# A change to a kernel

A Trainium2 kernel in Tile. Each change is traced through the code before it is run; then its result is given, and at the end why.

## The inputs

From the reference program:

~~~python
D_MODEL = 1024
BATCH = 1
SEQ = 1024
DEPTH = 1
DEC_BATCH = 8
DEC_SEQ = 4
PAST_LEN = 8192
PAGE_SIZE = 128
LRU_BW = 128
D_RNN = (4 * D_MODEL // 3) // LRU_BW * LRU_BW
LRU_BLOCKS = D_RNN // LRU_BW
CONV_W = 4
LRU_C = 8.0
GLA_HEADS = 4
GLA_DK_TOTAL = D_MODEL // 2
GLA_DV_TOTAL = D_MODEL
GLA_DK = GLA_DK_TOTAL // GLA_HEADS
GLA_DV = GLA_DV_TOTAL // GLA_HEADS
GLA_RANK = 16
GLA_TAU = 16.0
GLA_CHUNK = 16
D_FF = ((8 * D_MODEL // 3 + 255) // 256) * 256
EPS = 1e-6
IN_SIZES = (D_RNN, D_RNN, GLA_DK_TOTAL, GLA_DK_TOTAL, GLA_DV_TOTAL, GLA_DV_TOTAL, GLA_RANK, D_MODEL, D_MODEL)
N_IN = sum(IN_SIZES)
kernel_name = "hybrid_rglru_gla_adaln_decode_step"
_drawn_inputs = setup_inputs
def setup_inputs(seed: int = 0) -> dict:
    key = jax.random.key(seed)
    ks = jax.random.split(key, 32)
    nrm = jax.random.normal
    D = D_MODEL
    u = jax.random.uniform(ks[20], (DEPTH, D_RNN), minval=0.9, maxval=0.999)
    s = u ** (1.0 / LRU_C)
    lru_lambda = jnp.log(s) - jnp.log1p(-s)
    return {
        "x_prompt": nrm(ks[0], (BATCH, SEQ, D)),
        "x_sample": nrm(ks[1], (DEC_BATCH, DEC_SEQ, D)),
        "c_prompt": nrm(ks[2], (BATCH, D)),
        "c_sample": nrm(ks[3], (DEC_BATCH, D)),
        "state_conv": nrm(ks[4], (DEPTH, DEC_BATCH, CONV_W - 1, D_RNN)) * 0.5,
        "state_lru": nrm(ks[5], (DEPTH, DEC_BATCH, D_RNN)) * 0.5,
        "state_gla": nrm(ks[6], (DEPTH, DEC_BATCH, GLA_HEADS, GLA_DK, GLA_DV)) * 0.3,
        "norm1_g": 1.0 + 0.05 * nrm(ks[7], (DEPTH, D)),
        "norm2_g": 1.0 + 0.05 * nrm(ks[8], (DEPTH, D)),
        "ada_w": nrm(ks[9], (DEPTH, D, 6 * D)) * (0.3 * D ** -0.5),
        "ada_b": 0.05 * nrm(ks[10], (DEPTH, 6 * D)),
        "w_in": nrm(ks[11], (DEPTH, D, N_IN)) * D ** -0.5,
        "conv_w": nrm(ks[12], (DEPTH, CONV_W, D_RNN)) * CONV_W ** -0.5,
        "conv_b": 0.02 * nrm(ks[13], (DEPTH, D_RNN)),
        "lru_wa": nrm(ks[14], (DEPTH, LRU_BLOCKS, LRU_BW, LRU_BW)) * LRU_BW ** -0.5,
        "lru_ba": 0.02 * nrm(ks[15], (DEPTH, D_RNN)),
        "lru_wx": nrm(ks[16], (DEPTH, LRU_BLOCKS, LRU_BW, LRU_BW)) * LRU_BW ** -0.5,
        "lru_bx": 0.02 * nrm(ks[17], (DEPTH, D_RNN)),
        "lru_lambda": lru_lambda,
        "gla_wa2": nrm(ks[18], (DEPTH, GLA_RANK, GLA_DK_TOTAL)) * GLA_RANK ** -0.5,
        "gla_ba": 1.0 + 0.1 * nrm(ks[19], (DEPTH, GLA_DK_TOTAL)),
        "gla_norm_g": 1.0 + 0.05 * nrm(ks[21], (DEPTH, GLA_DV_TOTAL)),
        "proj_a": nrm(ks[22], (DEPTH, D_RNN, D)) * D_RNN ** -0.5,
        "proj_b": nrm(ks[23], (DEPTH, GLA_DV_TOTAL, D)) * GLA_DV_TOTAL ** -0.5,
        "w_out": nrm(ks[24], (DEPTH, D, D)) * D ** -0.5,
        "ffn_w1": nrm(ks[25], (DEPTH, D, 2 * D_FF)) * D ** -0.5,
        "ffn_w2": nrm(ks[26], (DEPTH, D_FF, D)) * D_FF ** -0.5,
        "final_g": 1.0 + 0.05 * nrm(ks[27], (D,)),
    }
def setup_inputs(seed=0):
    import zlib
    import numpy as np
    out = dict(_drawn_inputs(seed))
    spreads = {}
    factors = {'norm2_g': 6.706, 'lru_ba': 8.0, 'lru_bx': 7.561, 'gla_norm_g': 8.0}
    for name, (base, spread) in spreads.items():
        noise = np.random.default_rng([zlib.crc32(name.encode()), seed]).standard_normal(out[name].shape)
        drawn = base * np.exp(spread * noise) if base else spread * noise
        out[name] = __import__('jax').numpy.asarray(drawn.astype(out[name].dtype))
    for name, factor in factors.items():
        out[name] = (out[name] * factor).astype(out[name].dtype)
    return out
~~~

## The kernel

This version passes the check below. Parts that the changes do not touch are left out, as marked.

~~~python
from contextlib import ExitStack
import concourse.bass as bass
import concourse.tile as tile
from concourse import mybir
from concourse._compat import with_exitstack
F32 = mybir.dt.float32
F32R = mybir.dt.float32r
I32 = mybir.dt.int32
AF = mybir.ActivationFunctionType
OP = mybir.AluOpType
AX = mybir.AxisListType
PSUM = bass.MemoryType.PSUM
P = 128
D = 1024
KD = 8
NR = 10
NH = 4
NF = 22
NB = 8
TS = 4
HP = 512
NS = NB * TS
WID = (HP, HP + NS)
CHUNKS = ([(0, HP)], [(0, 272), (272, 272)])
LEVELS = (64, 32, 16, 8, 4, 2, 1)
EPS = 1e-6
EARLY = 4
AHEAD = 70
GSPLIT = (6, 5)
V_N1, V_N2, V_ADAB, V_CW, V_CB = 0, 8, 16, 64, 104
V_BA, V_BX, V_LAM, V_GBA, V_GN, V_FG = 114, 124, 134, 144, 148, 156
V_TOT = 164
T_UX, T_UG, T_Q, T_K, T_V, T_R, T_GA, T_GB = 0, 10, 20, 24, 28, 36, 44, 52
def bc(ap, shape):
    return ap.to_broadcast(shape)
def at(t, off, *dims):
    one = t[:, off:off + 1]
    return bass.AP(one.tensor, one.offset, [list(one.ap[0])] + [list(d) for d in dims])
@with_exitstack
def hybrid_layer(ctx, tc, I, O):
    nc = tc.nc
    pe, act, dve, pool, sp = nc.tensor, nc.scalar, nc.vector, nc.gpsimd, nc.sync
    def traced():
        return nc.cur_bb.bb.instructions
    def as_written(begin, engines):
        order = mybir.DependencyInfo(mybir.DependencyClass.NoSync, mybir.DependencyReason.DATA)
        for e in engines:
            mine = [i for i in list(traced())[begin:] if i.engine == e]
            for a, b in zip(mine, mine[1:]):
                tc.add_manual_dep(b, a.name, order, reason="as written")
    cp = ctx.enter_context(tc.tile_pool(name="cp", bufs=1))
    wp = ctx.enter_context(tc.tile_pool(name="wp", bufs=3))
    hp = ctx.enter_context(tc.tile_pool(name="hp", bufs=8))
    sbig = ctx.enter_context(tc.tile_pool(name="sbig", bufs=17))
    xp = ctx.enter_context(tc.tile_pool(name="xp", bufs=8))
    tp = ctx.enter_context(tc.tile_pool(name="tp", bufs=6))
    axp = ctx.enter_context(tc.tile_pool(name="axp", bufs=2, space=PSUM))
    def S(name, dt=F32):
        return sbig.tile([P, 2 * 544], dt, tag="S", name=name)
    def T(name, w=544):
        return tp.tile([P, w], F32, tag="t", name=name)
    def ACC(name):
        return tp.tile([P, 544], F32, tag="acc", name="acc" + name, bufs=2)
    mmp = ExitStack()
    mmk = [0, None]
    def mm_pool(banks):
        mmp.close()
        mmk[:] = banks, mmp.enter_context(tc.tile_pool(name=f"mm{banks}", bufs=6 // banks, space=PSUM))
    def mm(name):
        return mmk[1].tile([P, mmk[0], 512], F32, tag="mm", name=name)
    def ax(name):
        return axp.tile([P, 512], F32, tag="ax", name=name)
    ct = cp.tile([P, KD, 9], F32, name="ct")
    sp.dma_start(ct, I["cT"])
    vec = cp.tile([P, V_TOT], F32, name="vec")
    sp.dma_start(vec, I["vec"])
    ident = cp.tile([P, P], F32, name="ident")
    pool.dma_start(ident, I["ident"])
    lmask = cp.tile([P, 5, P], F32, name="lmask")
    bmask = cp.tile([P, NB], F32, name="bmask")
    hlru0 = cp.tile([P, NR, NB], F32, name="hlru0")
    sconv = cp.tile([P, NR, NB, 3], F32, name="sconv")
    def load_later():
        for t, src in (lmask, "lmask"), (bmask, "bmask"), (hlru0, "slru"), (sconv, "sconv"):
            sp.dma_start(t, I[src])
    wa2 = cp.tile([P, NH, P], F32R, name="wa2")
    ones = cp.tile([P, 1], F32, name="ones")
    pool.memset(ones, 1.0)
    eps = cp.tile([P, 1], F32, name="eps")
    pool.memset(eps, EPS)
    root = cp.tile([P, 1], F32, name="root")
    nvec = cp.tile([P, 2 * KD], F32, name="nvec")
    dve.tensor_scalar_mul(nvec, vec[:, V_N1:V_N1 + 2 * KD], -0.5 / D)
    fgw = cp.tile([P, KD], F32, name="fgw")
    rmask = cp.tile([P, 576], F32, name="rmask")
# ... lines 96 to 98 left out
    hist = cp.tile([P, NR, 3], F32, name="hist")
    pool.memset(hist, 0.0)
    hlast = cp.tile([P, NR], F32, name="hlast")
    sfin = cp.tile([P, NH, 256], F32, name="sfin")
    tails = cp.tile([P, NR, 36], F32, name="tails")
    mod = cp.tile([P, 48, 9], F32, name="mod")
    gains = cp.tile([P, 4, KD, 9], F32, name="gains")
    shd = cp.tile([P, 2, KD, NB], F32, name="shd")
    def load_raw(src, n, name):
        raw = wp.tile([P, 1024], F32, tag="raw", name=name + "_raw")
        sp.dma_start(raw[:, :n], src)
        return raw
    def load_w(src, n, name):
        return split_w(load_raw(src, n, name), n, name)
    def split_w(raw, n, name):
        hl = wp.tile([P, 2, 1024], F32R, tag="hl", name=name + "_hl", bufs=3)
        with tc.high_priority(AHEAD):
            act.activation(hl[:, 0, :n], raw[:, :n], AF.Copy)
            dve.tensor_sub(hl[:, 1, :n], raw[:, :n], hl[:, 0, :n].bitcast(F32))
        return hl
    held = {}
    def load_kept(key, src, n, name, last):
        if key in held:
            return held.pop(key)
        hl = load_w(src, n, name)
        if last:
            held[key] = hl
        return hl
    def split_apart(raw, n, name):
        hi, lo = S(name + "_hi", F32R), S(name + "_lo", F32R)
        act.activation(hi[:, :n], raw, AF.Copy)
        dve.tensor_sub(lo[:, :n], raw, hi[:, :n].bitcast(F32))
        return Apart(hi, lo)
    class Apart:
        def __init__(s, *of):
            s.of = of
        def __getitem__(s, at):
            rows, u, cols = at
            return s.of[u][rows, cols]
    def w_in_tile(t, name):
        return load_w(I["w_in"][t], 1024, name)
    def split(dst, src, n):
        act.activation(dst[:, 0:n], src, AF.Copy)
        dve.tensor_sub(dst[:, n:2 * n], src, dst[:, 0:n].bitcast(F32))
    cth = cp.tile([P, KD, 32], F32, name="cth")
    dve.memset(cth, 0.0)
    act.activation(cth[:, :, 0:9], ct, AF.Tanh, scale=0.5)
    dve.scalar_tensor_tensor(cth[:, :, 0:9], cth[:, :, 0:9], 1.0, ct, op0=OP.add, op1=OP.mult)
    def groups(t, n):
        return t.rearrange("p (j g m) -> p j m g", g=4, m=32)[:, :, 0:n, :]
    def ada_load(cc, k):
        raw = S(f"ada{cc}{k}")
        sp.dma_start(raw[:, :1024], I["ada_w"][cc, k])
        return raw
    def ada_loads(cc):
        return [ada_load(cc, k) for k in range(4)]
    def ada_mul(cc, ps, k, raw):
        c = 256 * (k // 2)
        for g in range(4):
            pe.matmul(ps[32 * g:32 * g + 32, c:c + 256], cth[:, 4 * (k % 2) + g, :], raw[:, g * 256:(g + 1) * 256],
                      start=(k % 2 == 0), stop=(k % 2 == 1), skip_group_check=True)
    def ada_row(cc, ps):
        row = T(f"adar{cc}")
        act.activation(row[:, :512], ps, AF.Copy)
        return row
    def ada_turn(cc, row):
        tps = ax(f"adat{cc}")
        for i in range(4):
            pe.transpose(tps[:, i * P:(i + 1) * P], row[:, i * P:(i + 1) * P], ident)
        mo = mod[:, 4 * cc:4 * cc + 4, :]
        dve.tensor_reduce(mo, groups(tps, 9), axis=AX.X, op=OP.add)
        dve.scalar_tensor_tensor(mo, mo, 0.5, bc(vec[:, V_ADAB + 4 * cc:V_ADAB + 4 * cc + 4].unsqueeze(2), [P, 4, 9]),
                                 op0=OP.mult, op1=OP.add)
        ada_derive(cc, mo)
    def ada_chunk(cc):
        ps = ax(f"adaps{cc}")
        for k in range(4):
            ada_mul(cc, ps, k, ada_load(cc, k))
            yield 0.5
        yield 0.0
        ada_turn(cc, ada_row(cc, ps))
        yield 0.5
    def ada_all(cc, raws):
        ps = ax(f"adaps{cc}")
        for k in range(4):
            ada_mul(cc, ps, k, raws[k])
        return ps
    def ada_derive(cc, mo):
        ch, j = cc // 2, 4 * (cc % 2)
        if ch in (1, 4):
            g0 = (V_N1 if ch == 1 else V_N2) + j
            dve.scalar_tensor_tensor(gains[:, ch // 4, j:j + 4, :], mo, 1.0, bc(nvec[:, g0:g0 + 4].unsqueeze(2), [P, 4, 9]),
                                     op0=OP.add, op1=OP.mult)
        if ch in (0, 3):
            sl = shd[:, ch // 3, j:j + 4, :]
            dve.tensor_sub(sl, mo[:, :, 1:9], bc(mo[:, :, 0:1], [P, 4, NB]))
        if ch in (2, 5):
            dve.tensor_scalar_mul(gains[:, 2 if ch == 2 else 3, j:j + 4, :], mo, 0.5)
    def ada_rest():
        for cc in range(4, 12):
            yield from ada_chunk(cc)
    vh = cp.tile([P, 28], F32, name="vh")
    lw = cp.tile([P, 6, NR], F32, name="lw")
    sp4 = cp.tile([P, NR], F32, name="sp4")
    def derive():
        wraw = S("wa2raw")
        w3 = wraw[:, :NH * P].rearrange("p (h m) -> p h m", m=P)
        pool.dma_start(w3, I["wa2"])
        act.activation(wa2, w3, AF.Copy)
        dve.tensor_sub(wa2[96:112], w3[96:112], wa2[96:112].bitcast(F32))
        dve.tensor_scalar_mul(vh[:, 0:20], vec[:, V_BA:V_BA + 20], 0.5)
        dve.tensor_scalar_mul(vh[:, 20:28], vec[:, V_GN:V_GN + 8], -0.25 / 256)
        dve.tensor_scalar_mul(fgw, vec[:, V_FG:V_FG + KD], -0.5 / D)
        lam = vec[:, V_LAM:V_LAM + NR]
        dve.scalar_tensor_tensor(lw[:, 0], lam, -1.0, lam, op0=OP.mult, op1=OP.min)
        act.activation(lw[:, 1], lw[:, 0], AF.Exp)
        dve.tensor_scalar_add(lw[:, 2], lw[:, 1], 2.0)
        dve.reciprocal(lw[:, 2], lw[:, 2])
        dve.tensor_mul(lw[:, 1], lw[:, 1], lw[:, 2])
        dve.tensor_mul(lw[:, 2], lw[:, 1], lw[:, 1])
        dve.memset(lw[:, 3], 1.0 / 17.0)
        for kk in range(7, -1, -1):
            dve.tensor_mul(lw[:, 3], lw[:, 3], lw[:, 2])
            dve.tensor_scalar_add(lw[:, 3], lw[:, 3], 1.0 / (2 * kk + 1))
        dve.tensor_mul(lw[:, 3], lw[:, 3], lw[:, 1])
        dve.tensor_scalar(lw[:, 4], lam, -1.0, 0.0, op0=OP.mult, op1=OP.max)
        dve.scalar_tensor_tensor(lw[:, 5], lw[:, 3], 2.0, lw[:, 4], op0=OP.mult, op1=OP.add)
        dve.tensor_scalar_mul(sp4, lw[:, 5], -4.0)
    def sums(acc, w, name):
        pieces = [(ax("nps" + name)[:, :min(w, HP)], 0, min(w, HP))]
        if w > HP:
            pieces.append((ax("npt" + name)[:, :w - HP], HP, w))
        for ps, lo, hi in pieces:
            for i, a in enumerate(acc):
                pe.matmul(ps, bc(ones, [P, P]), a[:, lo:hi], start=(i == 0), stop=(i == len(acc) - 1))
        return pieces
    def root_of(pieces, w, n, name):
        y, t = T("ry" + name), T("rt" + name)
        for ps, lo, hi in pieces:
            act.activation(y[:, lo:hi], ps, AF.Abs_reciprocal_sqrt, scale=1.0 / n, bias=eps)
        act.activation(t[:, :w], y[:, :w], AF.Square)
        for ps, lo, hi in pieces:
            dve.scalar_tensor_tensor(t[:, lo:hi], ps, n * EPS, t[:, lo:hi], op0=OP.add, op1=OP.mult)
        dve.scalar_tensor_tensor(t[:, :w], t[:, :w], -3.0 * n, y[:, :w], op0=OP.add, op1=OP.mult)
        return t
    def drain(g):
        for _ in g:
            pass
    def chain(*gs):
        for g in gs:
            yield from g
    def weave(g, extra, n):
        for w in g:
            yield w + sum(next(extra, 0.0) for _ in range(n))
    def side(g, extra):
        for w in g:
            next(extra, None)
            yield w
        yield from extra
    def mix(main, fill):
        credit = 0.0
        for want in main:
            credit = min(credit, 3.0) - want
            while credit < 0:
                got = next(fill, None)
                if got is None:
                    break
                credit += got
    def in_time(t, u):
        return t[:, :HP].rearrange("p (m u n) -> p m u n", u=2, n=P)[:, :, u, :]
    class Half:
        def __init__(s, hf):
            s.hf, s.N = hf, WID[hf]
            s.n = "ab"[hf]
            s.whole = (0, s.N, None, None)
            s.parts = [(0, 256, 0, 0), (256, 256, 0, 256)] if hf == 0 else [(0, 272, 0, 0), (272, 272, 1, 0)]
            s.tiled = None if hf == 0 else [(0, 256, 0, 0), (256, 288, 1, 0)]
            s.adas = ada_rest() if hf == 0 else iter(())
            s.early = {}
            s.lr_raw = None
        def ada(s, n):
            return sum(next(s.adas, 0.0) for _ in range(n))
        def pv(s, ps):
            return ps[:, 0, :] if s.hf == 0 else ps[:, :, :272]
        def sv(s, t):
            return t if s.hf == 0 else t.rearrange("p (c n) -> p c n", c=2)
        def cols(s, part):
            return slice(part[0], part[0] + part[1])
        def psv(s, ps, part):
            return s.pv(ps) if part[2] is None else ps[:, part[2], part[3]:part[3] + part[1]]
        def gemm(s, ps, hl, nk, rhs, k0=0, first=True, last=True, part=None, hk=0, split=None):
            N = s.N
            if part is None:
                pieces = split or ([(0, HP, 0, 0)] if s.hf == 0 else s.parts)
            else:
                pieces = [part]
            for kt in range(nk):
                x = rhs[k0 + kt]
                wh = hl[:, 0, (hk + kt) * P:(hk + kt + 1) * P]
                wl = hl[:, 1, (hk + kt) * P:(hk + kt + 1) * P]
                st, en = first and kt == 0, last and kt == nk - 1
                for o, w, bank, off in pieces:
                    out = ps[:, bank, off:off + w]
                    pe.matmul(out, wh, x[:, o:o + w], start=st, stop=False)
                    pe.matmul(out, wh, x[:, N + o:N + o + w], start=False, stop=False)
                    pe.matmul(out, wl, x[:, o:o + w], start=False, stop=en)
        def add_sq(s, acc, x, w, i, name, apart=False):
            if i == 0:
                act.activation(acc[0][:, :w], x, AF.Square)
                return
            sq = T("sq" + name)
            act.activation(sq[:, :w], x, AF.Square)
            if i < KD - 1 or not apart:
                dve.tensor_add(acc[0][:, :w], acc[0][:, :w], sq[:, :w])
            else:
                acc.append(sq)
        def norm(s, acc, w, box, name):
            pieces = sums(acc, w, name)
            yield 5
            box.append(root_of(pieces, w, D, name))
            yield 1.5
        def modulate(s, hs, xs, rb, part, kts, gslot, sh0, name):
            N = s.N
            o, w = part[0], part[1]
            for kt in kts:
                xn = T(f"xn{name}{kt}")
                g0 = gains[:, gslot, kt, 0:1]
                if o + w > HP:
                    e = HP - o
                    sv = lambda t: t.rearrange("p (b t) -> p b t", t=TS)
                    xv = sv(xs[kt][:, e:w])
                    fx = cp.tile([P, NB, TS], F32, tag="fx", name=f"fm{name}{kt}", bufs=2)
                    dve.tensor_mul(fx, xv, sv(rb[:, e:w]))
                    dve.tensor_mul(fx, fx, bc(gains[:, gslot, kt, 1:9].unsqueeze(2), [P, NB, TS]))
                dve.scalar_tensor_tensor(xn[:, :w], xs[kt], g0, rb[:, :w], op0=OP.mult, op1=OP.mult)
                if o + w > HP:
                    dve.tensor_add(sv(xn[:, e:w]), fx, bc(shd[:, gslot, kt, :].unsqueeze(2), [P, NB, TS]))
                s.shift(hs, xn, part, kt, sh0, name)
                yield 0.0
        def shift(s, hs, xn, part, kt, sh0, name):
            N = s.N
            o, w = part[0], part[1]
            b0 = mod[:, sh0 + kt, 0:1]
            if len(hs) <= kt:
                hs.append(hp.tile([P, 2 * 544], F32R, tag="h", name=f"h{name}{kt}"))
            h = hs[kt]
            act.activation(h[:, o:o + w], xn[:, :w], AF.Identity, bias=b0)
            dve.scalar_tensor_tensor(h[:, N + o:N + o + w], xn[:, :w], b0, h[:, o:o + w].bitcast(F32),
                                     op0=OP.add, op1=OP.subtract)
        def load_x(s):
            N = s.N
            s.xs = []
            s.acc = [ACC("1" + s.n)]
            for i in range(4):
                xt = S(f"x{s.n}{i}")
                sp.dma_start(xt[:, :2 * N], I["x" + s.n][:, i * 2 * N:(i + 1) * 2 * N])
                s.xs += [xt[:, :N], xt[:, N:2 * N]]
            for kt in range(KD):
                s.add_sq(s.acc, s.xs[kt], N, kt, f"1{s.n}{kt}", s.hf == 0)
        def norm1_sum(s):
            s.rb1 = []
            yield from s.norm(s.acc, s.N, s.rb1, "1" + s.n)
        def norm1(s):
            box = s.rb1
            s.h = []
            for q in range(2):
                yield from s.modulate(s.h, s.xs, box[0], s.whole, range(4 * q, 4 * q + 4), 0, 0, "1" + s.n)
        def scaled(s, kts):
            xns = {}
            for kt in kts:
                xns[kt] = T(f"xn1{s.n}{kt}")
                dve.scalar_tensor_tensor(xns[kt][:, :s.N], s.xs[kt], gains[:, 0, kt, 0:1], s.rb1[0][:, :s.N], op0=OP.mult, op1=OP.mult)
            return xns
        def begin(s):
            begin = len(traced())
            occupy(rmask, 8)
            s.load_x()
            a2, a0 = ada_loads(2), ada_loads(0)
            s.lr_raw = S("lr_raw")[:, :1024]
            sp.dma_start(s.lr_raw, I["w_lr"])
            ts = (T_Q, T_Q + 1, T_K, T_K + 1)
            raws = [load_raw(I["w_in"][t], 1024, f"early{t}") for t in ts[:2]]
            a3, a1 = ada_loads(3), ada_loads(1)
            raws += [load_raw(I["w_in"][t], 1024, f"early{t}") for t in ts[2:]]
            sums = s.norm1_sum()
            next(sums)
            row = ada_row(2, ada_all(2, a2))
            drain(sums)
            ada_turn(2, row)
            xns = s.scaled(range(4))
# ... lines 389 to 394 left out
            s.h = []
            hl, ps = [None] * 4, [mm(f"early{t}") for t in ts]
            def weights(i):
                hl[i] = (split_w if i < 3 else split_apart)(raws[i], 1024, f"early{ts[i]}")
            def part(i, kt):
                s.gemm(ps[i], hl[i], 1, s.h, kt, kt == 0, False, hk=kt)
# ... lines 401 to 420 left out
            for kt in range(4):
                part(3, kt)
            s.early = {t: (ps[i], hl[i]) for i, t in enumerate(ts)}
            for kt in range(4, 8):
                s.shift(s.h, xns[kt], s.whole, kt, 0, "1" + s.n)
            as_written(begin, (mybir.EngineType.PE, mybir.EngineType.Activation, mybir.EngineType.DVE))
        def lr_weights(s):
            n = s.n
            raw = s.lr_raw if s.hf == 0 else load_raw(I["w_lr"], 1024, "lr" + n)
            hl = S("lr_hl" + n, F32R)
            w = s.lr_w = hl[:, :1024].rearrange("p (k m) -> p k m", m=P)
            r3 = raw.rearrange("p (k m) -> p k m", m=P)
            act.activation(hl[:, :1024], raw, AF.Copy)
            dve.tensor_sub(w[:, :, 32:48], r3[:, :, 32:48], w[:, :, 32:48].bitcast(F32))
            s.lr_ps = mm("lrps" + n)
        def lr_part(s, kt):
            ps, w = s.lr_ps, s.lr_w
            for ci, (o, wd) in enumerate(CHUNKS[s.hf]):
                pe.matmul(ps[:, ci, :wd], w[:, kt, :], s.h[kt][:, o:o + wd], start=(kt == 0), stop=False)
                pe.matmul(ps[:, ci, :wd], w[:, kt, :], s.h[kt][:, s.N + o:s.N + o + wd], start=False, stop=(kt == KD - 1))
        def lr(s):
            n = s.n
            if s.hf:
                s.lr_weights()
            for kt in range(4 * (1 - s.hf), KD):
                s.lr_part(kt)
            ps = s.lr_ps
            yield 3.5
            s.lrt = tp.tile([P, 544], F32R, tag="acc", name="lrt" + n, bufs=2)
            act.activation(s.sv(s.lrt[:, :s.N]), s.pv(ps), AF.Copy)
            lo = s.sv(s.lrt[64:80, :s.N])
            dve.tensor_sub(lo, s.pv(ps)[64:80], lo.bitcast(F32))
        def proj_h(s, t, name, split=None):
            if t in s.early:
                ps, hl = s.early.pop(t)
                s.gemm(ps, hl, 4, s.h, 4, False, True, hk=4)
                return ps
            ps = mm(name)
            s.gemm(ps, w_in_tile(t, name), KD, s.h, split=split)
            return ps
        def by_tiles(s, dst, i, ps, func, **kw):
            d = dst[:, :1024].rearrange("p (u n) -> p u n", u=2)[:, :, i * 256:(i + 1) * 256]
            if s.hf == 0:
                act.activation(d, ps[:, 0, :].rearrange("p (u n) -> p u n", u=2), func, **kw)
            else:
                act.activation(d, ps[:, :, :256], func, **kw)
                act.activation(dst[:, 1024 + i * NS:1024 + (i + 1) * NS], ps[:, 1, 256:288], func, **kw)
        def qk(s, pr, box):
            n, N = f"{s.n}{pr}", s.N
            z, q, k = S("z" + n), S("q" + n), S("k" + n)
            for i in range(2):
                ps = s.proj_h(T_Q + 2 * pr + i, f"qps{n}{i}", s.tiled)
                s.by_tiles(q, i, ps, AF.Copy, scale=float(128 ** -0.5))
                yield 5.2
            for i in range(2):
                h = 2 * pr + i
                ps = mm(f"zps{n}{i}")
                for o, w, ci, off in s.tiled or [(0, HP, 0, 0)]:
                    pe.matmul(ps[:, ci, :w], wa2[:, h, :], s.lrt[:, o:o + w], start=True, stop=True)
                s.by_tiles(z, i, ps, AF.Identity, bias=vec[:, V_GBA + h:V_GBA + h + 1])
            yield 1.8
            for i in range(2):
                ps = s.proj_h(T_K + 2 * pr + i, f"kps{n}{i}", s.tiled)
                s.by_tiles(k, i, ps, AF.Copy)
                yield 5.2
            box += [z, q, k]
        def values(s, pr, vts):
            n, N = f"{s.n}{pr}", s.N
# ... lines 489 to 491 left out
            def tp_(i, c, vt, vs, vf):
# ... lines 493 to 497 left out
                if s.hf:
# ... lines 499 to 501 left out
                    vr = tp.tile([P, 4, NS], F32R, tag="vr", name=f"vr{n}{i}{c}", bufs=2)
# ... lines 503 to 524 left out
        def gla(s, pr, z, q, k, vg, vts):
# ... lines 526 to 563 left out
            if s.hf:
                atts = tp.tile([NS, 64], F32, tag="atts", name="atts" + n, bufs=2)
# ... lines 566 to 573 left out
            def keys():
                for i in range(2):
                    tps = ax(f"ktp{n}{i}")
                    for t in range(4):
                        pe.transpose(tps[:, t * P:(t + 1) * P], ke[:, i * 512 + t * P:i * 512 + (t + 1) * P], ident)
                    act.activation(ktt[:, i * 512:(i + 1) * 512], tps, AF.Copy)
            def smp(t, u, b):
                return t[:, 1024:1088].rearrange("p (s two b) -> p s two b", two=2, b=b)[:, :, u, :]
            def keys_at(t, b):
                return at(t, 0, (2 * b, 256 // b), (512 + b, 2), (1, b))
            def queries_at(t, b):
                return at(t, b, (512 - b, 2), (2 * b, 256 // b), (1, b))
            def packed(w, b):
                return at(w, 0, (2 * b, 256 // b), (b, 2), (1, b)), at(w, 512, (256, 2), (b, 256 // b), (1, b))
            def lev_a(li):
# ... lines 589 to 594 left out
                if lim > 1024:
                    mid = bc(smp(b_, 0, b)[:, :, b - 1:b], [P, NS // b, b])
                    dve.tensor_sub(smp(w, 0, b), mid, smp(b_, 0, b))
                    dve.tensor_sub(smp(w, 1, b), smp(b_, 1, b), mid)
                act.activation(w[:, :lim], w[:, :lim], AF.Exp, scale=1.0 / 16)
                return w, b, lim
            def lev_b(w, b, lim):
                wk, wq = packed(w, b)
                dve.tensor_mul(wk, wk, keys_at(k, b))
                dve.tensor_mul(wq, wq, queries_at(q, b))
                if lim > 1024:
                    dve.tensor_mul(smp(w, 0, b), smp(w, 0, b), smp(k, 0, b))
                    dve.tensor_mul(smp(w, 1, b), smp(w, 1, b), smp(q, 1, b))
            def lev_c(li, w, b, lim):
                sps = ax(f"sps{n}{b}")
                if b >= 32:
                    for e in range(4):
                        for r in range(0, P, b):
                            u, g = r // b % 2, e * 64 // b + r // (2 * b)
                            pe.matmul(sps[r:r + b, e * b:(e + 1) * b], w[:, e * P + r:e * P + r + b],
                                      w[:, 512 + 256 * u + g * b:512 + 256 * u + (g + 1) * b], start=True, stop=True,
                                      skip_group_check=True)
                    return sps, None
                both = lambda t: t.rearrange("p (u n) -> p u n", u=2)
                for e in range(4):
                    pe.matmul(both(sps)[:, :, e * 64:(e + 1) * 64], w[:, e * P:(e + 1) * P],
                              both(w[:, 512:1024])[:, :, e * 64:(e + 1) * 64], start=True, stop=True)
                s2 = None
                if lim > 1024:
                    s2 = ax(f"sqs{n}{b}")
                    for i in range(2):
                        c = 1024 + i * NS
                        up = w[:, c:c + NS].rearrange("p (s two b) -> p s two b", two=2, b=b)[:, :, 1, :]
                        pe.matmul(s2[:NS, i * 16:(i + 1) * 16], w[:, c:c + NS], up, start=True, stop=True)
                return sps, s2
            def lev_d(li, sps, s2):
                b = LEVELS[li]
                def put(dst, src, nq, nt, w, u=0):
                    dst = dst[:nq].rearrange("p (t s two b) -> p t s two b", t=nt, two=2, b=b)[:, :, :, 1 - u, :]
                    msk = bc(lmask[:nq, li - 2, u * 64:u * 64 + w].bitcast(I32).unsqueeze(1), [nq, nt, w])
                    dve.copy_predicated(dst, msk.rearrange("p t (s b) -> p t s b", b=b),
                                        src.rearrange("p (t s b) -> p t s b", t=nt, b=b))
# ... lines 637 to 645 left out
                if s2 is not None:
                    put(atts, s2[:NS, :32], NS, 2, 16)
            wa = lev_a(0)
            pc = None
# ... lines 650 to 664 left out
            for i in range(2):
# ... lines 666 to 669 left out
                for t in range(4):
                    u = t % 2 * 2 + t // 2
                    c = t % 2 * 512 + i * 256 + t // 2 * P
                    for v in range(2):
                        o = (po[v] if s.hf == 0 else po[:, v])[:, u * P:(u + 1) * P]
                        pe.matmul(o, vt[:, u * 256 + v * P:u * 256 + (v + 1) * P], att[:, c:c + P],
                                  start=True, stop=st_prev is None)
                        if st_prev is not None:
                            pe.matmul(o, st_prev[:, v * P:(v + 1) * P], qe[:, c:c + P], start=False, stop=True)
                    ups = ax(f"ups{n}{i}{t}")
                    pe.matmul(ups[:, :256], ktt[:, c:c + P], vt[:, u * 256:(u + 1) * 256],
                              start=True, stop=True)
                    if t == 3 and s.hf == 0:
                        st = sfin[:, h, :]
                    else:
                        st = tp.tile([P, 256], F32, tag="st", name=f"st{n}{i}{t}", bufs=2)
                    if st_prev is None:
                        dve.tensor_copy(st, ups[:, :256])
                    else:
                        ec = c if t % 2 else c + P - 1
                        dve.scalar_tensor_tensor(st, st_prev, e0[:, ec:ec + 1], ups[:, :256], op0=OP.mult, op1=OP.add)
                    st_prev = st
                    yield 0.5
                yield 3
                ot = S(f"o{n}{i}")
                o3 = hv(ot[:, :W2])
                if s.hf == 0:
                    for v in range(2):
                        act.activation(o3[:, v, :HP], po[v], AF.Copy)
                else:
                    act.activation(o3[:, :, :HP], po, AF.Copy)
                if s.hf:
                    pool.dma_start(O["gla_p"][:, h, :], st_prev)
                    vs = vts[2 * i + 1]
                    kr = tp.tile([P, 4, NS], F32R, tag="vr", name=f"kr{n}{i}", bufs=2)
                    kes = bc(ke[:, 1024 + i * NS:1024 + (i + 1) * NS].unsqueeze(1), [P, 2, NS])
                    dve.tensor_copy(kr[:, 0:2, :], kes)
                    dve.tensor_sub(kr[:, 2:4, :], kes, kr[:, 0:2, :].bitcast(F32))
                    qt = T(f"qm{n}{i}")
                    qm = qt[:, :NB * NS].rearrange("p (b j) -> p b j", b=NB)
                    dve.memset(qm, 0.0)
                    dve.tensor_copy(qt[:, :NB * 36].rearrange("p (b j) -> p b j", j=36)[:, :, 0:TS],
                                    qe[:, 1024 + i * NS:1024 + (i + 1) * NS].rearrange("p (b j) -> p b j", j=TS))
                    yield 1
                    tps = ax(f"ktq{n}{i}")
                    pe.transpose(tps[:, :P], kr.rearrange("p a b -> p (a b)").bitcast(F32), ident)
                    kem = S(f"kem{n}{i}", F32R)
                    dve.tensor_mul(kem[:, :1024].rearrange("p (b k) -> p b k", b=NB), bc(tps[:, :P].unsqueeze(1), [P, NB, P]),
                                   bc(bmask.unsqueeze(2), [P, NB, P]))
                    sts = []
                    for g in range(2):
                        s0 = S(f"s0{n}{i}{g}")
                        sp.dma_start(s0[:, :1024], I["sgla"][h, :, g * 1024:(g + 1) * 1024])
                        sts.append(s0)
                    yield 2
                    pos = ax(f"pos{n}{i}")
                    for b in range(NB):
                        g = 32 * (b % 4)
                        pe.matmul(pos[g:g + 32, :256], qm[:, b, :], sts[b // 4][:, (b % 4) * 256:(b % 4 + 1) * 256], start=(b < 4),
                                  stop=(3 < b < 7), skip_group_check=True)
                    pe.matmul(pos[96:128, :256], atts[:, i * NS:(i + 1) * NS], vs[0], start=False, stop=True, skip_group_check=True)
                    osb = T(f"osb{n}{i}")[:, :256]
                    act.activation(osb, pos[:, :256], AF.Copy)
                    for b in range(0, NB, 2):
                        ups = ax(f"upt{n}{i}{b}")
                        for d in range(2):
                            pe.matmul(ups[:, d * 256:(d + 1) * 256], kem[:, (b + d) * P:(b + d + 1) * P], vs[1], start=True, stop=True)
                        for d in range(2):
                            sv = sts[(b + d) // 4][:, ((b + d) % 4) * 256:((b + d) % 4 + 1) * 256]
                            ec = 1024 + i * NS + (b + d) * TS + TS - 1
                            dve.scalar_tensor_tensor(sv, sv, e0[:, ec:ec + 1], ups[:, d * 256:(d + 1) * 256], op0=OP.mult, op1=OP.add)
                        yield 1
                    pot = ax(f"pot{n}{i}")
                    for v in range(2):
                        pe.transpose(pot[:, v * P:(v + 1) * P], osb[:, v * P:(v + 1) * P], ident)
                    dve.tensor_reduce(o3[:, :, HP:], groups(pot[:, :256], NS), axis=AX.X, op=OP.add)
                    for g in range(2):
                        pool.dma_start(O["gla_s"][h, :, g * 1024:(g + 1) * 1024], sts[g][:, :1024])
                os_.append(ot)
            s.os_ += os_
            accs = []
            for i in range(2):
                sq = S(f"osq{n}{i}")
                act.activation(sq[:, :W2], os_[i][:, :W2], AF.Square)
                ac = T(f"oac{n}{i}")
                dve.tensor_add(ac[:, :N], sq[:, :N], sq[:, N:W2])
                accs.append(ac)
            s.oacc = accs
        def head_norm(s, pr):
            n, N, accs = f"{s.n}{pr}", s.N, s.oacc
            os_ = s.os_[2 * pr:2 * pr + 2]
            for i in range(2):
                pieces = sums([accs[i]], N, f"o{n}{i}")
                yield 2
                rb = root_of(pieces, N, 256, f"o{n}{i}")
                o3 = os_[i][:, :2 * N].rearrange("p (v n) -> p v n", v=2)
                dve.tensor_mul(o3, o3, bc(rb[:, :N].unsqueeze(1), [P, 2, N]))
                yield 3
        def r_tiles(s):
            N = s.N
            s.sr = []
            for j in range(8):
                ps = s.proj_h(T_R + j, f"rps{s.n}{j}")
                tr = xp.tile([P, 544], F32, tag="X", name=f"sr{s.n}{j}")
                act.activation(s.sv(tr[:, :N]), s.pv(ps), AF.Tanh, scale=0.5)
                dve.scalar_tensor_tensor(s.sv(tr[:, :N]), s.sv(tr[:, :N]), 1.0, s.pv(ps), op0=OP.add, op1=OP.mult)
                s.sr.append(tr)
                yield 5.2
        def y_b_tiles(s):
            N = s.N
            s.y_b = []
            for j in range(8):
                tr = s.sr[j]
                dve.scalar_tensor_tensor(tr[:, :N], s.os_[j // 2][:, (j % 2) * N:(j % 2 + 1) * N], vh[:, 20 + j:21 + j], tr[:, :N],
                                         op0=OP.mult, op1=OP.mult)
                y = S(f"yb{s.n}{j}", F32R)
                split(y, tr[:, :N], N)
                s.y_b.append(y)
        def lru_x(s, nb):
            N, n = s.N, f"{s.n}{nb}"
            ps = s.proj_h(T_UX + nb, "uxps" + n, s.tiled)
            buf = T("ub" + n, 576)
            for u in range(2):
                src = (ps[:, 0, u * 256:(u + 1) * 256] if s.hf == 0 else ps[:, u, :256]).rearrange("p (m n) -> p m n", m=2)
                act.activation(in_time(buf[:, 3:3 + HP], u), src[:, :, ::-1] if u else src, AF.Copy)
            if s.hf:
                sb = buf[:, 515:571].rearrange("p (b t) -> p b t", t=7)
                act.activation(sb[:, :, 3:7], ps[:, 1, 256:288].rearrange("p (b t) -> p b t", t=TS), AF.Copy)
                pool.tensor_copy(sb[:, :, 0:3], sconv[:, nb])
            pool.tensor_copy(buf[:, 0:3], hist[:, nb])
            if s.hf == 0:
                pool.tensor_copy(hist[:, nb], buf[:, HP:HP + 3])
            else:
                pool.tensor_copy(tails[:, nb, 0:3], buf[:, HP:HP + 3])
                pool.tensor_copy(tails[:, nb, 4:28].rearrange("p (b t) -> p b t", t=3), sb[:, :, 4:7])
            cv = T("cv" + n, 576)
            cw = lambda i: vec[:, V_CW + i * NR + nb:V_CW + i * NR + nb + 1]
            L = HP if s.hf == 0 else 568
            xc = T("xc" + n)
            act.activation(cv[:, :L], buf[:, 0:L], AF.Identity, scale=cw(0), bias=vec[:, V_CB + nb:V_CB + nb + 1])
            for i in (1, 2):
                dve.scalar_tensor_tensor(cv[:, :L], buf[:, i:i + L], cw(i), cv[:, :L], op0=OP.mult, op1=OP.add)
            dve.scalar_tensor_tensor(xc[:, :HP], buf[:, 3:3 + HP], cw(3), cv[:, :HP], op0=OP.mult, op1=OP.add)
            if s.hf:
                dve.scalar_tensor_tensor(xc[:, HP:].rearrange("p (b t) -> p b t", t=TS), sb[:, :, 3:7], cw(3),
                                         cv[:, 512:568].rearrange("p (b t) -> p b t", t=7)[:, :, 3:7], op0=OP.mult, op1=OP.add)
            return xc
        def lru_gate(s, nb, m, xc):
# ... lines 818 to 820 left out
            for g, c in (g1, 0), (g2, P):
                for o, w, bank, off in [(0, HP, 0, 0)] if s.hf == 0 else s.parts:
                    pe.matmul(g[:, bank, off:off + w], gw[:, c:c + P], xc[:, o:o + w], start=True, stop=True)
            tr, ti = T("tr" + n), T("ti" + n)
            act.activation(s.sv(tr[:, :N]), s.pv(g1), AF.Tanh, scale=0.5, bias=vh[:, nb:nb + 1])
            act.activation(s.sv(ti[:, :N]), s.pv(g2), AF.Tanh, scale=0.5, bias=vh[:, 10 + nb:11 + nb])
            dve.scalar_tensor_tensor(ti[:, :N], ti[:, :N], 1.0, xc[:, :N], op0=OP.add, op1=OP.mult)
            a = S("la" + n)
            s4 = sp4[:, nb:nb + 1]
            act.activation(a[:, :N], tr[:, :N], AF.Exp, scale=s4, bias=s4)
            act.activation(tr[:, :N], tr[:, :N], AF.Tanh, scale=s4, bias=s4)
            act.activation(m, a[:, :N], AF.Square)
            dve.scalar_tensor_tensor(m, m, 1.0, tr[:, :N], op0=OP.add, op1=OP.mult)
            return a, ti
        def lru_g(s, nb, beta, a, ti):
            N, n = s.N, f"{s.n}{nb}"
            ps = s.proj_h(T_UG + nb, "ugps" + n)
            gg = T("gg" + n)
            act.activation(s.sv(gg[:, :N]), s.pv(ps), AF.Square)
            dve.scalar_tensor_tensor(s.sv(gg[:, :N]), s.sv(gg[:, :N]), 1.0 / 0.044715, s.pv(ps), op0=OP.add, op1=OP.mult)
            act.activation(gg[:, :N], gg[:, :N], AF.Tanh, scale=0.7978845608028654 * 0.044715)
            dve.scalar_tensor_tensor(s.sv(gg[:, :N]), s.sv(gg[:, :N]), 1.0, s.pv(ps), op0=OP.add, op1=OP.mult)
            dve.tensor_mul(ti[:, :N], ti[:, :N], beta)
            if s.hf:
                a0, b0 = a[:, HP:544:TS], ti[:, HP:544:TS]
                t8 = cp.tile([P, NB], F32, tag="t8", name="t8" + n, bufs=2)
# ... lines 847 to 849 left out
            hh = a[:, 544:544 + N]
            dve.tensor_tensor_scan(hh, a[:, :N], ti[:, :N], hlast[:, nb:nb + 1] if s.hf else 0.0, op0=OP.mult, op1=OP.add)
            if s.hf == 0:
                pool.tensor_copy(hlast[:, nb:nb + 1], hh[:, HP - 1:HP])
# ... lines 854 to 865 left out
        def lru(s):
            N = s.N
            xs, ms, gs = {}, {}, {}
            def gate(nb):
                if nb % 2 == 0:
                    ms[nb // 2] = tp.tile([P, 2 * 544], F32, tag="m2t", name=f"lm{s.n}{nb}", bufs=1)
                m2 = ms[nb // 2]
                gs[nb] = s.lru_gate(nb, m2[:, (nb % 2) * N:(nb % 2 + 1) * N], xs.pop(nb))
                if nb % 2:
                    act.activation(m2[:, :2 * N], m2[:, :2 * N], AF.Sqrt, scale=-0.25)
            def out(nb):
                s.lru_g(nb, ms[nb // 2][:, (nb % 2) * N:(nb % 2 + 1) * N], *gs.pop(nb))
# ... lines 878 to 897 left out
        def merge_b(s):
            N = s.N
            s.mb = []
            for j in range(KD):
                n = f"{s.n}{j}"
                ps = s.proj_h(T_GB + j, "gbps" + n)
                tg = T("gb" + n)
                act.activation(s.sv(tg[:, :N]), s.pv(ps), AF.Tanh, scale=0.5)
                yield 5.2
                p2 = mm("pbps" + n)
                s.gemm(p2, load_w(I["proj_b"][j], 1024, "pb" + n), 8, s.y_b)
                m = xp.tile([P, 544], F32, tag="X", name="mb" + n)
                dve.scalar_tensor_tensor(s.sv(m[:, :N]), s.sv(tg[:, :N]), 1.0, s.pv(p2), op0=OP.add, op1=OP.mult)
                s.mb.append(m)
                yield 5.2
        def merge_a(s):
            N, mb = s.N, s.mb
            s.m = []
            for j in range(KD):
                n = f"{s.n}{j}"
                ps = s.proj_h(T_GA + j, "gaps" + n)
                tg = T("ga" + n)
                act.activation(s.sv(tg[:, :N]), s.pv(ps), AF.Tanh, scale=0.5)
                p2 = mm("paps" + n)
                s.gemm(p2, load_w(I["proj_a"][2 * j], 640, "pa0" + n), 5, s.y_a, 0, True, False)
                s.gemm(p2, load_w(I["proj_a"][2 * j + 1], 640, "pa1" + n), 5, s.y_a, 5, False, True)
                dve.scalar_tensor_tensor(s.sv(tg[:, :N]), s.sv(tg[:, :N]), 1.0, s.pv(p2), op0=OP.add, op1=OP.mult)
                dve.tensor_add(tg[:, :N], tg[:, :N], mb[j][:, :N])
                m = S("m" + n, F32R)
                split(m, tg[:, :N], N)
                s.m.append(m)
        def residual(s, dst, ps, slot, j, src, part, name):
            o, w = part[0], part[1]
# ... lines 931 to 934 left out
            if smp and part[2] is not None:
                e = HP - o
                dve.scalar_tensor_tensor(d[:, :e], pv[:, :e], gains[:, slot, j, 0:1], src[:, :e], op0=OP.mult, op1=OP.add)
                fx = cp.tile([P, NB, TS], F32, tag="fx", name="fx" + name, bufs=2)
                sv = lambda t: t[:, e:w].rearrange("p (b t) -> p b t", t=TS)
# ... lines 940 to 942 left out
            if smp:
                fx = cp.tile([P, NB, TS], F32, tag="fx", name="fx" + name, bufs=2)
# ... lines 945 to 950 left out
        def out_proj(s, part, acc):
            o, w = part[0], part[1]
            for q in range(KD):
# ... lines 954 to 959 left out
                if o == 0:
                    s.x.append(xp.tile([P, 544], F32, tag="X", name="xm" + n))
# ... lines 962 to 964 left out
                yield w * 24 / 2400.0
        def norm2(s, part, acc):
            box = []
            yield from s.norm(acc, part[1], box, f"2{s.n}{part[0]}")
            xs = [t[:, s.cols(part)] for t in s.x]
            for _ in s.modulate(s.h2, xs, box[0], part, range(KD), 1, 24, f"2{s.n}{part[0]}"):
                yield 0.8
# ... lines 972 to 992 left out
        def ffn1_first(s, part, n):
            for f in range(n) if part[0] == 0 else range(n - 1, -1, -1):
                if part[0] == 0:
                    s.act.append(S(f"fa{s.n}{f}", F32R))
                yield from s.pair(f, part, s.act[f])
        def ffn1(s, g, f0=0):
            if f0 == 0:
                s.act = []
            for f in range(11 * g + f0, 11 * g + 11):
                a = S(f"fa{s.n}{f}", F32R)
                yield from s.pair(f, s.whole, a)
                s.act.append(a)
        def ffn2(s, g, part, acc=None):
            o, w = part[0], part[1]
            back = part[2] is not None and o == 0
            fr = part[2] is not None and o > 0
            for q in range(KD):
# ... lines 1010 to 1022 left out
                yield w * 33 / 2400.0
        def finish(s, part, acc, queues=(pool,)):
            o, w = part[0], part[1]
            box = []
# ... lines 1027 to 1083 left out
    A, B = Half(0), Half(1)
    mm_pool(1)
    idle = mm("idle")[:, 0]
    def occupy(src, n):
        for _ in range(n):
            pe.matmul(idle, src[:, :P], src[:, :512], start=True, stop=True, skip_group_check=True)
# ... lines 1090 to 1098 left out
    acc = [ACC("3a")]
# ... lines 1100 to 1115 left out
_OUTS = {
# ... lines 1117 to 1119 left out
def _tiles(w):
    import numpy as np
    k, n = w.shape
    return np.ascontiguousarray(w.reshape(k // P, P, n // P, P).transpose(2, 1, 0, 3).reshape(n // P, P, k))
def _feat(x):
    import numpy as np
    t, f = x.shape
    return x.T.reshape(f // P, P, t).transpose(1, 0, 2)
def _stored():
    import numpy as np
    t = np.arange(HP).reshape(4, P)
    return np.concatenate([t[0], t[2], t[1][::-1], t[3][::-1]])
# ... lines 1132 to 1178 left out
def kernel(**inputs):
# ... lines 1180 to 1184 left out
    I = {k: nc.dram_tensor("in_" + k, v.shape, F32, kind="ExternalInput").ap() for k, v in arrays.items()}
    O = {k: nc.dram_tensor("out_" + k, s, F32, kind="ExternalOutput").ap() for k, s in _OUTS.items()}
# ... lines 1187 to 1205 left out
~~~

## The check

Each version is built for the chip and then run in the instruction-level simulator with its race detector on. The run must end, and the outputs must be finite and agree with the reference within bounds. A version can fail by a data race, a semaphore race, a deadlock, NaN or inf, wrong values, a read of memory that it has not written, or a refusal by the build. The simulator fills memory that was never written with NaN and refuses most reads of bytes that still belong to an earlier tile. Tile gives a tile its slot at its first write; tiles of one tag take their slots in the order in which the code first writes them, while other ready work may be reordered; a deadlock over slots is found when the kernel is built.

## Change 1, to the kernel above

~~~diff
--- before.py
+++ after.py
@@ -224,23 +224,26 @@
         dve.tensor_scalar(lw[:, 4], lam, -1.0, 0.0, op0=OP.mult, op1=OP.max)
         dve.scalar_tensor_tensor(lw[:, 5], lw[:, 3], 2.0, lw[:, 4], op0=OP.mult, op1=OP.add)
         dve.tensor_scalar_mul(sp4, lw[:, 5], -4.0)
-    def sums(acc, w, name):
-        pieces = [(ax("nps" + name)[:, :min(w, HP)], 0, min(w, HP))]
+    def sums(of, w, name):
+        pieces = [(ax(f"nps{name}{h}")[:, :min(w, HP)], h, 0, min(w, HP)) for h in range(len(of))]
         if w > HP:
-            pieces.append((ax("npt" + name)[:, :w - HP], HP, w))
-        for ps, lo, hi in pieces:
-            for i, a in enumerate(acc):
-                pe.matmul(ps, bc(ones, [P, P]), a[:, lo:hi], start=(i == 0), stop=(i == len(acc) - 1))
+            rest = ax("npt" + name)
+            pieces += [(rest[:, h * NS:(h + 1) * NS], h, HP, w) for h in range(len(of))]
+        for ps, h, lo, hi in pieces:
+            for i, a in enumerate(of[h]):
+                pe.matmul(ps, bc(ones, [P, P]), a[:, lo:hi], start=(i == 0), stop=(i == len(of[h]) - 1))
         return pieces
-    def root_of(pieces, w, n, name):
-        y, t = T("ry" + name), T("rt" + name)
-        for ps, lo, hi in pieces:
-            act.activation(y[:, lo:hi], ps, AF.Abs_reciprocal_sqrt, scale=1.0 / n, bias=eps)
-        act.activation(t[:, :w], y[:, :w], AF.Square)
-        for ps, lo, hi in pieces:
-            dve.scalar_tensor_tensor(t[:, lo:hi], ps, n * EPS, t[:, lo:hi], op0=OP.add, op1=OP.mult)
-        dve.scalar_tensor_tensor(t[:, :w], t[:, :w], -3.0 * n, y[:, :w], op0=OP.add, op1=OP.mult)
-        return t
+    def roots(pieces, ys, w, n, name):
+        ts = [T(f"rt{name}{h}") for h in range(len(ys))]
+        for ps, h, lo, hi in pieces:
+            act.activation(ys[h][:, lo:hi], ps, AF.Abs_reciprocal_sqrt, scale=1.0 / n, bias=eps)
+        for y, t in zip(ys, ts):
+            act.activation(t[:, :w], y[:, :w], AF.Square)
+        for ps, h, lo, hi in pieces:
+            dve.scalar_tensor_tensor(ts[h][:, lo:hi], ps, n * EPS, ts[h][:, lo:hi], op0=OP.add, op1=OP.mult)
+        for y, t in zip(ys, ts):
+            dve.scalar_tensor_tensor(t[:, :w], t[:, :w], -3.0 * n, y[:, :w], op0=OP.add, op1=OP.mult)
+        return ts
     def drain(g):
         for _ in g:
             pass
@@ -313,9 +316,9 @@
             else:
                 acc.append(sq)
         def norm(s, acc, w, box, name):
-            pieces = sums(acc, w, name)
+            pieces = sums([acc], w, name)
             yield 5
-            box.append(root_of(pieces, w, D, name))
+            box.append(roots(pieces, acc[:1], w, D, name)[0])
             yield 1.5
         def modulate(s, hs, xs, rb, part, kts, gslot, sh0, name):
             N = s.N
@@ -758,13 +761,12 @@
         def head_norm(s, pr):
             n, N, accs = f"{s.n}{pr}", s.N, s.oacc
             os_ = s.os_[2 * pr:2 * pr + 2]
-            for i in range(2):
-                pieces = sums([accs[i]], N, f"o{n}{i}")
-                yield 2
-                rb = root_of(pieces, N, 256, f"o{n}{i}")
+            pieces = sums([[a] for a in accs], N, "o" + n)
+            yield 4
+            for i, rb in enumerate(roots(pieces, accs, N, 256, "o" + n)):
                 o3 = os_[i][:, :2 * N].rearrange("p (v n) -> p v n", v=2)
                 dve.tensor_mul(o3, o3, bc(rb[:, :N].unsqueeze(1), [P, 2, N]))
-                yield 3
+            yield 4
         def r_tiles(s):
             N = s.N
             s.sr = []
~~~

### Trace

1. The diff, hunk by hunk.
 - `sums(of, w, name)` takes a list of accumulator lists. It creates one `ax` tile per entry for columns 0 to 512, plus one shared `rest` tile when `w > HP`. This touches PSUM tag "ax" in pool `axp`.
 - `roots` replaces `root_of`. It takes `ys` from the caller, creates one `rt` tile per entry in tag "t", and runs in four passes, two over the pieces and two over the entries at full width.
 - `norm` passes `[acc]` and uses `acc[:1]` as `ys`, so tag "acc" is overwritten and one "t" tile disappears.
 - `head_norm` calls `sums` once for both heads, yields 4, calls `roots` once with `accs` as `ys`, multiplies both outputs, and yields 4. The old form handled one head at a time.

2. `norm`, which has one entry. For half 0, w = 512 and h = 0: one `ax` tile, pieces `(ps, 0, 0, 512)`. For w = 544 there are two `ax` tiles, and `rest[:, 0:32]` covers columns 512 to 544, since `WID[1] = 544` and `NS = 32`. For a part of 256 or 272 columns there is one tile. These are the counts of the old `npt` form. The slice width `NS` equals `w - HP` only at w = 544. The printed widths above 512 are only 544, so every shape matches.

3. Does overwriting the accumulator in `norm` lose a value? The matmuls read `a[:, lo:hi]` for every entry of `acc`, including an appended `sq`. Only afterwards does `act.activation(ys[h][:, lo:hi], ps, ...)` write `acc[0]`. The write follows the reads in the code and depends on their product in `ps`, and the framework tracks write-after-read. For a two-piece sum, the write to columns 0:512 does not overlap the second piece's read of 512:544. In `begin` the order is `next(sums)`, then the ada row, then `drain(sums)`, and no printed line reads `s.acc` after that. The box receives `t`, as before. Callers inside `finish` are left out. The printed route is sound.

4. Operands in `roots`. The input is a PSUM fp32 tile and the output is SBUF fp32. The DVE step has one PSUM input, `ps`, and one SBUF input, `ts[h]`, so the Trainium skill's limit of one PSUM tensor input for a VectorE instruction holds. In-place `t` has the same pattern as before. The arithmetic per column is unchanged: y, y squared, (sum + n·EPS)·y², minus 3n, times y. The values are the same.

5. `head_norm` on half 0. `accs` has two tiles and N = 512, so `len(of) = 2` and `w > HP` is false. The first trip creates `npso a0 0`, the second `npso a0 1` (spaces only for reading). The pool is `axp = ... bufs=2, space=PSUM`, and each tile is [P, 512] fp32, 2 KiB, one bank. Two slots serve two tiles. Both stay live across `yield 4`. Whatever the fill traces there with an `ax` tile would need a slot whose readers are traced later. The orchestration that picks the fill is left out, so this stays a possible fault only. Within the call itself half 0 can proceed: `roots` reads both tiles and needs no third.

6. `head_norm` on half 1. N = 544, so `w > HP` is true. Pieces in order:
 - `nps..0`, h = 0, columns 0:512.
 - `nps..1`, h = 1, columns 0:512.
 - `rest[:, 0:32]`, h = 0, columns 512:544.
 - `rest[:, 32:64]`, h = 1, columns 512:544.
 This is three tiles of tag "ax". First writes occur in the order of the matmul loop: tile 0, tile 1, `rest`. The slot count is 2, so `rest` needs tile 0 or tile 1 to be released first.

7. Could tile 0 be released without `rest`? The question is which reads of tile 0 exist and what they need. The readers are the activation `act.activation(ys[0][:, 0:512], ps, AF.Abs_reciprocal_sqrt, ...)` and the later `dve.scalar_tensor_tensor(ts[0][:, 0:512], ps, n * EPS, ts[0][:, 0:512], ...)`.
 The first needs only tile 0. The second needs `ts[0][:, 0:512]`, written by `act.activation(t[:, :w], y[:, :w], AF.Square)` with w = 544.
 That Square reads `y` columns 512:544, which come from the activation over piece three, whose `ps` is `rest[:, 0:32]`. That piece is written by the matmul waiting for the slot.
 The cycle is: the `rest` matmul waits for tile 0's release; the release waits for the DVE read; the DVE read waits for the Square; the Square waits for the activation on `rest`; that activation waits for the `rest` matmul.

8. Does tile 1 open a way out? Its DVE reader needs `ts[1][:, 0:512]`, from a Square over `ys[1][:, :544]`, whose last 32 columns come from `rest[:, 32:64]`. It is the same cycle with h = 1. Both slots are therefore held, and reordering ready work does not help, since every link is a data dependency or a slot release. The old code had two `ax` tiles per head on half 1 and released both in `root_of` before the next head's `sums`, so two slots were enough.

9. Is half 1's `head_norm` really reached? `A, B = Half(0), Half(1)` creates it. `gla` has an `if s.hf` branch that fills `o3[:, :, HP:]` and sets `s.oacc`, and `y_b_tiles` consumes the normalized `s.os_`. The calling lines are left out, but the pooled output for the second half cannot be formed without this normalization, and `head_norm` is the only printed place that does it.

10. Could `axp` have other banks? `mm_pool` uses `bufs=6 // banks` with `banks` banks per tile, six banks in all. With the two of `axp` that makes the eight banks per partition that the Trainium skill gives for PSUM. The pool has exactly `bufs=2`, and tag "ax" is used everywhere.

11. Tag "t" in `roots`: accs 0, accs 1, rt 0, rt 1 make four live tiles of six. The old peak was three (acc 1, ry, rt) once acc 0 was read. How many others are live depends on the woven generators, which are left out. No finding here.

12. Shared bank of `rest`: the matmuls of h = 0 and h = 1 each have `start=True, stop=True` over disjoint columns 0:32 and 32:64, and each list has one entry. Clearing the bank's bits by the second start does not affect finished data. This closes as correct.

13. Weighing. The arithmetic, shapes and in-place reuse hold. The half-1 `head_norm` needs three simultaneous `ax` tiles from two slots, and the cycle in step 7 holds on every schedule. A slot cycle is found while the kernel is built, before any value is computed. The possible shortages in steps 5 and 11 would be the same kind of fault. The forecast is a deadlock over the "ax" slots.

Verdict before the run: it deadlocks (chance of passing: 3 in 100).

### Result

The version deadlocked.

~~~text
DeadlockException: Deadlock detected!
Tile nptob0_9083 (needed by I-9086, InstMatmult from kernel.py::234) is waiting for a slot of tag 'ax' of pool 'axp' (bufs=2); all of that tag's slots are held by npsob00_9081, npsob01_9082.
Tile lwb2_raw_10097 (needed by I-10098, InstDMACopy from kernel.py::109) is waiting for a slot of tag 'raw' of pool 'wp' (bufs=3); all of that tag's slots are held by lwb0_raw_9665, lwb1_raw_9683, ugpsb1_raw_9992.
Tile ugpsb1_hl_9994 (needed by I-9995, InstActivation from kernel.py::116) is waiting for a slot of tag 'hl' of pool 'wp' (bufs=3); all of that tag's slots are held by ugpsb0_hl_9802, uxpsb2_hl_9719, uxpsb3_hl_9908.
If the tiles on a line above must be live at the same time, raise bufs= for their tag or give some of them another tag.
  line 1189, in kernel: with tile.TileContext(nc) as tc:
~~~

## Trying a fix

Steps 6 to 8 found this fault: `nptob0_9083` is half 1's `rest`, refused an 'ax' slot because `npsob00_9081` and `npsob01_9082` hold both (bufs=2). The link to cut is step 7's full-width `Square`; the 'raw' and 'hl' lines name later lru work, likely stalled behind it.

~~~diff
--- before.py
+++ after.py
@@ -238,6 +238,6 @@
         for ps, h, lo, hi in pieces:
             act.activation(ys[h][:, lo:hi], ps, AF.Abs_reciprocal_sqrt, scale=1.0 / n, bias=eps)
-        for y, t in zip(ys, ts):
-            act.activation(t[:, :w], y[:, :w], AF.Square)
+        for ps, h, lo, hi in pieces:
+            act.activation(ts[h][:, lo:hi], ys[h][:, lo:hi], AF.Square)
         for ps, h, lo, hi in pieces:
             dve.scalar_tensor_tensor(ts[h][:, lo:hi], ps, n * EPS, ts[h][:, lo:hi], op0=OP.add, op1=OP.mult)
~~~

With `Square` per piece, both readers of `npsob00` need only columns 0:512, so its slot goes to `rest` before `rest` is computed. The early write of `accs[0]` overlaps no pending read of columns 512:544. No slot, bank or tile is added, and each column keeps its arithmetic. The cure needs dependencies tracked by column range, and left-out fill work traced at `yield 4` could close another cycle over 'ax' or 't'. Passing is more likely than not. Chance of passing: 77 in 100.

The patched version passed the check.

The run confirms that splitting the `Square` by piece cures the deadlock in the checked build; the patched version was not run on a chip. It also shows that neither risk in the forecast, dependency tracking by column range or a second cycle in the left-out fill work, stops this build. The batching of both heads stays. On half 1 each head now has two `Square` instructions, of 512 and 32 columns, where it had one, and so does a `norm` over 544 columns.

## Why change 1 failed

The deciding rule is that a slot is free only after its tile's last access, which for these tiles is a read. It comes from the message and the stated slot behaviour. Three tiles may pass through two slots only if at least one holder has no reader that depends on the waiting tile.

Before the change, one head at a time took two "ax" tiles on half 1, so the full-width `Square` never waited for a third.

On a chip. The build stops while the instructions are being ordered, so no program exists and nothing reaches a chip.

The trace in hindsight. The forecast was right. Step 7 decided it, following the full-width `Square` back to the matmul that waits for a slot; step 8 closed the other slot in the same way. Step 9 inferred the call on half 1 while the calling lines are left out; the "b0" in the tile names confirms it. The doubts in step 5 (another "ax" user during half 0's `yield 4`) and step 11 (tag "t") rest on left-out lines. The patched version keeps that yield and the same tiles, and it was built and passed, so neither brings a deadlock there.

To carry over. When a change batches several reductions over PSUM tiles, count the tiles of the tag for the widest case, and check whether every holder has a reader that depends on the tile still waiting for a slot, as a whole-width operation can bring about.
